# A change to a kernel

A Trainium2 kernel in Tile for eight cores. Each change is traced through the code before it is run; then its result is given, and at the end why.

## The inputs

From the reference program:

~~~python
D_MODEL = 1024
BATCH = 1
SEQ = 256
DEPTH = 2
DN_HEADS = 8
DN_DK = 128
DN_DV = 128
DN_CONV = 4
DN_CHUNK = 64
SB_HEADS = 8
SB_DH = 64
SB_BLOCK = 128
D_FF = 3584
N_EXPERTS = 8
TOP_K = 2
MOE_BLOCK = 128
EPS = 1e-6
N_DENSE = (DEPTH + 1) // 2
N_MOE = DEPTH // 2
N_BRANCH = 2
DN_QK = DN_HEADS * DN_DK
DN_V = DN_HEADS * DN_DV
SB_W = SB_HEADS * SB_DH
_WIDTHS = (2 * DN_QK + DN_V, DN_V, DN_HEADS, DN_HEADS, SB_W, SB_W, SB_W, N_BRANCH * D_MODEL)
IN_COLS = sum(_WIDTHS)
SPLIT_AT = tuple(int(s) for s in np.cumsum(_WIDTHS)[:-1])
kernel_name = "hybrid_deltanet_stickbreaking_moe_adaln"
_drawn_inputs = setup_float32
def setup_float32(seed: int = 0) -> dict:
    key = jax.random.key(0)
    ks = jax.random.split(key, 26)
    f32 = jnp.float32
    def nrm(k, shape, scale):
        return jax.random.normal(k, shape, f32) * scale
    L = DEPTH
    dt = jnp.exp(jax.random.uniform(ks[9], (L, DN_HEADS), f32, math.log(1e-3), math.log(1e-1)))
    return {
        "x": nrm(ks[0], (BATCH, SEQ, D_MODEL), 1.0),
        "c": nrm(ks[1], (BATCH, D_MODEL), 1.0),
        "ada_w": nrm(ks[2], (L, D_MODEL, 6 * D_MODEL), 0.5 * D_MODEL ** -0.5),
        "ada_b": nrm(ks[3], (L, 6 * D_MODEL), 0.02),
        "norm_mix": 1.0 + nrm(ks[4], (L, D_MODEL), 0.05),
        "norm_ffn": 1.0 + nrm(ks[5], (L, D_MODEL), 0.05),
        "w_in": nrm(ks[6], (L, D_MODEL, IN_COLS), D_MODEL ** -0.5),
        "conv_w": nrm(ks[7], (L, DN_CONV, 2 * DN_QK + DN_V), DN_CONV ** -0.5),
        "dn_a_log": jnp.log(jax.random.uniform(ks[8], (L, DN_HEADS), f32, 1.0, 16.0)),
        "dn_dt_bias": dt + jnp.log(-jnp.expm1(-dt)),
        "dn_out_norm": 1.0 + nrm(ks[10], (L, DN_DV), 0.05),
        "w_up_dn": nrm(ks[11], (L, DN_V, D_MODEL), DN_V ** -0.5),
        "w_up_sb": nrm(ks[12], (L, SB_W, D_MODEL), SB_W ** -0.5),
        "w_out": nrm(ks[13], (L, D_MODEL, D_MODEL), D_MODEL ** -0.5),
        "ffn_w1": nrm(ks[14], (N_DENSE, D_MODEL, D_FF), D_MODEL ** -0.5),
        "ffn_w3": nrm(ks[15], (N_DENSE, D_MODEL, D_FF), D_MODEL ** -0.5),
        "ffn_w2": nrm(ks[16], (N_DENSE, D_FF, D_MODEL), D_FF ** -0.5),
        "router_w": nrm(ks[17], (N_MOE, D_MODEL, N_EXPERTS), D_MODEL ** -0.5),
        "router_b": nrm(ks[18], (N_MOE, N_EXPERTS), 0.01),
        "moe_w1": nrm(ks[19], (N_MOE, N_EXPERTS, D_MODEL, D_FF), D_MODEL ** -0.5),
        "moe_w3": nrm(ks[20], (N_MOE, N_EXPERTS, D_MODEL, D_FF), D_MODEL ** -0.5),
        "moe_w2": nrm(ks[21], (N_MOE, N_EXPERTS, D_FF, D_MODEL), D_FF ** -0.5),
        "final_norm": 1.0 + nrm(ks[22], (D_MODEL,), 0.05),
    }
def setup_float32(seed=0):
    import zlib
    import numpy as np
    out = dict(_drawn_inputs(seed))
    spreads = {}
    factors = {'norm_mix': 2.989, 'dn_out_norm': 5.083, 'router_b': 32.734, 'norm_ffn': 4.529}
    for name, (base, spread) in spreads.items():
        noise = np.random.default_rng([zlib.crc32(name.encode()), seed]).standard_normal(out[name].shape)
        drawn = base * np.exp(spread * noise) if base else spread * noise
        out[name] = __import__('jax').numpy.asarray(drawn.astype(out[name].dtype))
    for name, factor in factors.items():
        out[name] = (out[name] * factor).astype(out[name].dtype)
    return out
def setup_inputs():
    return {k: jnp.asarray(v).astype(jnp.bfloat16) for k, v in setup_float32(0).items()}
~~~

## The kernel

This version passes the check below. Parts that the changes do not touch are left out, as marked.

~~~python
import numpy as np
import concourse.bass as bass
from concourse import mybir
ALL = ("core_a", "core_b", "hbm")
F32 = mybir.dt.float32
F16 = mybir.dt.float16
BF = mybir.dt.bfloat16
ALU = mybir.AluOpType
AF = mybir.ActivationFunctionType
AX = mybir.AxisListType
GROUPS = [list(range(8))]
EPS = 1e-6
LN_SET = "natural_log_exp_and_others"
SILU_SET = "silu_and_others"
NW = 962
C_K, C_Q, C_V, C_SV, C_BA, C_SQ, C_Z, C_GD, C_GS = 0, 128, 256, 384, 448, 450, 578, 706, 834
def input_shard_spec():
    return {
        "c": (None, ALL),
        "ada_w": (None, ALL, None),
        "norm_ffn": (None, ALL),
        "final_norm": (ALL,),
# ... lines 23 to 52 left out
T_ID, T_TRIU, T_TRILS, T_TRIUS, T_CAPQ, T_CAPLT, T_CAPL, T_IOTA, T_LV0 = range(9)
N_TAB = 15
def kernel(tc, ins, outs):
    nc = tc.nc
    pid = nc.partition_id()
    table = nc.inline_tensor(_tables())
    DEP = lambda cls: mybir.DependencyInfo(cls, mybir.DependencyReason.DATA)
    NOSYNC, SYNC = mybir.DependencyClass.NoSync, mybir.DependencyClass.Sync
    sb = tc.sbuf_pool(name="sb", bufs=1)
    sbw = tc.sbuf_pool(name="sbw", bufs=1)
    bigp = tc.sbuf_pool(name="big", bufs=1)
    psp = tc.psum_pool(name="psp", bufs=1)
    with sb as sb, sbw as sbw, bigp as big, psp as psp:
        rot = {"banks": list(range(8)), "i": 0}
        def bank(b, dt=F32):
            return psp.tile([128, 512 if dt == F32 else 1024], dt, name=f"ps{b}", tag=f"ps{b}")
        def ps(dt=F32):
            rot["i"] += 1
            return bank(rot["banks"][rot["i"] % len(rot["banks"])], dt)
        def S(shape, dt, name, tag=None):
            return sb.tile(shape, dt, name=name, tag=tag or name)
        CH = 8192
        A0, A1 = 14 * CH, 20 * CH
        reg = {"next": A0, "off": {}, "on": True}
        SZ = {F32: 4, F16: 2, BF: 2}
        def WO(shape, dt, name, tag=None, bufs=1):
            return sbw.tile(shape, dt, name=name, tag=tag or name, bufs=bufs)
        def RX(shape, name):
            t = sbw.tile([128, 8 * 258], F16, name=name, tag="rx", bufs=3)
            return t[0:shape[0], 0:8 * shape[2]].rearrange("p (r f) -> p r f", r=8)
        def W(shape, dt, name, bufs=1):
            if not reg["on"]:
                return WO(shape, dt, name)
            if name == "X" and name not in reg["off"]:
                reg["off"]["X"] = reg["next"]
                reg["next"] += 3072
            if name not in reg["off"]:
                size = (int(np.prod(shape[1:])) * SZ[dt] + 31) // 32 * 32
                reg["off"][name] = reg["next"]
                reg["next"] += size * bufs
                assert reg["next"] <= A1, (name, reg["next"] - A1)
            return big.tile(shape, dt, name=name, tag="A_" + name, offset=reg["off"][name], bufs=bufs)
        phase = {"pre": None, "insts": []}
        def act_phase(set_name):
            pre = nc.scalar.preload_act_table_set(set_name)
            for i in phase["insts"]:
                tc.add_manual_dep(pre.ins, i.ins.name, DEP(NOSYNC), reason="table order")
            phase["pre"], phase["insts"] = pre, []
        def act(out, in_, func, **kw):
            i = nc.scalar.activation(out, in_, func, **kw)
            if phase["pre"] is not None:
                tc.add_manual_dep(i.ins, phase["pre"].ins.name, DEP(NOSYNC), reason="table order")
            phase["insts"].append(i)
            return i
        act_phase(LN_SET)
        def bt(shape, dt, name, off):
            return big.tile(shape, dt, name=name, offset=off)
        w_in = [big.tile([128, 8, NW], BF, name=f"w_in{l}", tag="w_in", offset=12 * CH, bufs=1) for l in range(1)]
        f1 = bt([128, 8, 448], BF, "f1", 6 * CH)
        f3 = bt([128, 8, 448], BF, "f3", 6 * CH + 7168)
        f2 = bt([112, 4, 1024], BF, "f2", 6 * CH + 14336)
        ada = [bt([128, 6144], BF, "ada0", 9 * CH), bt([128, 6144], BF, "ada1", 9 * CH + 12288)]
        tab = S([128, N_TAB, 128], F16, "tab")
        tsrc = table[:].rearrange("p (n f) -> p n f", f=128)
        nc.scalar.dma_start(out=tab[:, 0:2, :], in_=tsrc[:, 0:2, :])
        cT = S([128, 1], BF, "cT")
        nc.sync.dma_start(out=cT[:], in_=ins["c"][:, :].rearrange("o p -> p o"))
        nc.sync.dma_start(out=ada[0][:, 0:2048], in_=ins["ada_w"][0, :, 0:2048])
        xf = big.tile([128, 2, 1024], BF, name="xf", offset=A0)
        reg["next"] += 4096
        nc.sync.dma_start(out=xf[:], in_=ins["x"][0].rearrange("(t p) d -> p t d", p=128))
        V_AB, V_CW, V_NM, V_NF, V_FN, V_ON, V_ABA, V_NMA = 0, 12, 36, 38, 40, 41, 43, 59
        NV = 67
        vrow = S([NV, 128], BF, "vrow")
        nc.scalar.dma_start(out=vrow[V_ABA:V_ABA + 16, :], in_=ins["ada_b"][0, 0:2048].rearrange("(r c) -> r c", c=128))
        nc.scalar.dma_start(out=vrow[V_NMA:V_NMA + 8, :], in_=ins["norm_mix"][0].rearrange("(r c) -> r c", c=128))
        nc.scalar.dma_start(out=vrow[12:36, :], in_=ins["conv_w"].rearrange("l i (s c) -> (l i s) c", s=3)[:, bass.ds(pid * 128, 128)])
        nc.scalar.dma_start(out=vrow[0:12, :], in_=ins["ada_b"].rearrange("l (s c) -> (l s) c", s=6)[:, bass.ds(pid * 128, 128)])
        nc.scalar.dma_start(out=vrow[36:38, :], in_=ins["norm_mix"][:, bass.ds(pid * 128, 128)])
        nc.scalar.dma_start(out=vrow[38:40, :], in_=ins["norm_ffn"][:, :])
        nc.scalar.dma_start(out=vrow[40:41, :], in_=ins["final_norm"][:].unsqueeze(0))
        nc.scalar.dma_start(out=vrow[41:43, :], in_=ins["dn_out_norm"][:, :])
        alog = S([128, 2], BF, "alog")
        nc.scalar.dma_start(out=alog[:], in_=ins["dn_a_log"][:, :].rearrange("l o -> o l").broadcast_to([128, 2]))
        dtb = S([128, 2], BF, "dtb")
        nc.scalar.dma_start(out=dtb[:], in_=ins["dn_dt_bias"][:, :].rearrange("l o -> o l").broadcast_to([128, 2]))
        xb = S([128, 2, 128], BF, "xb")
        nc.scalar.dma_start(out=xb[:], in_=ins["x"][0].rearrange("(t p) d -> p t d", p=128)[:, :, bass.ds(pid * 128, 128)])
        nc.scalar.dma_start(out=tab[:, 2:N_TAB, :], in_=tsrc[:, 2:N_TAB, :])
        rbb = S([128, 8], BF, "rbb")
        nc.scalar.dma_start(out=rbb[:], in_=ins["router_b"][:, :].broadcast_to([128, 8]))
        rw = S([128, 8], BF, "rw")
        nc.scalar.dma_start(out=rw[:], in_=ins["router_w"][0])
        wba = [S([128, 8, 16], BF, f"wba{l}", "wba") for l in range(1)]
        def load_w_in(l):
            src = ins["w_in"][l].rearrange("(k p) c -> p k c", p=128)
            if l:
                w_in.append(big.tile([128, 8, NW], BF, name=f"w_in{l}", tag="w_in", offset=12 * CH, bufs=1))
            t = w_in[l]
            o = pid * 128
            for dst, base in ((C_K, 1024), (C_Q, 0), (C_V, 2048)):
                nc.sync.dma_start(out=t[:, :, dst:dst + 128], in_=src[:, :, bass.ds(o + base, 128)])
            wb = wba[0] if l == 0 else S([128, 8, 16], BF, "wba1", "wba")
            nc.sync.dma_start(out=wb[:], in_=src[:, :, 4096:4112])
            h = pid * 64
            for dst, base in ((C_SV, 4112 + 1024), (C_SQ, 4112), (C_SQ + 64, 4112 + 512)):
                nc.sync.dma_start(out=t[:, :, dst:dst + 64], in_=src[:, :, bass.ds(h + base, 64)])
            for dst, base in ((C_Z, 3072), (C_GD, 5648), (C_GS, 6672)):
                nc.sync.dma_start(out=t[:, :, dst:dst + 128], in_=src[:, :, bass.ds(o + base, 128)])
            nc.vector.tensor_copy(t[:, :, C_BA:C_BA + 2], wb[:].rearrange("p k (a h) -> p k a h", a=2)[:, :, :, bass.ds(pid, 1)].rearrange("p k a h -> p k (a h)"))
        load_w_in(0)
        nc.sync.dma_start(out=ada[0][:, 2048:6144], in_=ins["ada_w"][0, :, 2048:6144])
        wud, wus, wo = [], [], []
        def load_up(l):
            a = S([128, 8, 128], BF, f"wud{l}", "wud")
            nc.sync.dma_start(out=a[:], in_=ins["w_up_dn"][l].rearrange("(k p) c -> p k c", p=128))
            b = S([64, 8, 128], BF, f"wus{l}", "wus")
            nc.sync.dma_start(out=b[:], in_=ins["w_up_sb"][l].rearrange("(k p) c -> p k c", p=64))
            c = S([128, 8, 128], BF, f"wo{l}", "wo")
            nc.sync.dma_start(out=c[:], in_=ins["w_out"][l].rearrange("(k p) c -> p k c", p=128))
            wud.append(a), wus.append(b), wo.append(c)
        load_up(0)
        nc.sync.dma_start(out=ada[1][:], in_=ins["ada_w"][1])
        nc.sync.dma_start(out=f1[:], in_=ins["ffn_w1"][0].rearrange("(k p) c -> p k c", p=128))
        nc.sync.dma_start(out=f3[:], in_=ins["ffn_w3"][0].rearrange("(k p) c -> p k c", p=128))
        nc.sync.dma_start(out=f2[:], in_=ins["ffn_w2"][0].rearrange("(k p) c -> p k c", p=112))
        def load_moe():
            for i in range(7):
                for j, (lst, nm) in enumerate(((m1, "moe_w1"), (m3, "moe_w3"))):
                    t = bt([128, 8, 512], BF, f"{nm}_{i}", (2 * i + j) * CH)
                    nc.sync.dma_start(out=t[:], in_=ins[nm][0, 0].rearrange("(k p) c -> p k c", p=128)[:, :, i * 512:(i + 1) * 512])
                    lst.append(t)
        def load_w2(i):
            t = bt([128, 4, 1024], BF, f"moe_w2_{i}", (14 + i if i < 6 else 0) * CH)
            nc.sync.dma_start(out=t[:], in_=ins["moe_w2"][0, 0].rearrange("(k p) c -> p k c", p=128)[:, i * 4:(i + 1) * 4, :])
            m2.append(t)
        m1, m3, m2 = [], [], []
        T = lambda n: tab[:, n, :]
        id16 = T(T_ID)
        idbf = S([128, 128], BF, "idbf")
# ... lines 193 to 195 left out
        triu = S([128, 128], F32, "triu")
        nc.vector.tensor_copy(triu[:], T(T_TRIU))
        trils = S([128, 128], F32, "trils")
        nc.vector.tensor_copy(trils[:], T(T_TRILS))
        ones32 = S([128, 128], F32, "ones32")
        nc.vector.memset(ones32[:], 1.0)
        onesbf = S([128, 128], BF, "onesbf")
# ... lines 203 to 205 left out
        nc.vector.memset(epsc[:, 1:2], EPS * 128.0)
        mhalf = S([128, 2], F32, "mhalf")
        nc.vector.memset(mhalf[:], -0.5)
        pv = ps(BF)
        nc.tensor.transpose(pv[:, 0:NV], vrow[:], idbf[0:NV, 0:NV])
        vec = S([128, NV], F32, "vec")
        nc.vector.tensor_copy(vec[:], pv[:, 0:NV])
        sumw = S([128, 2, 3], F32, "sumw")
# ... lines 214 to 218 left out
        def build_diag(l):
            for i in range(12):
                nc.vector.tensor_scalar(diag[l][:, i, :], idbf[:], vec[:, V_CW + 12 * l + i:V_CW + 12 * l + i + 1], None, op0=ALU.mult)
        px = ps(BF)
        for t in range(2):
            nc.tensor.transpose(px[:, 128 * t:128 * t + 128], xb[:, t, :], idbf[:])
        xs = S([128, 256], F32, "xs")
        nc.vector.tensor_copy(xs[:], px[:, 0:256])
        cact = S([128, 2], F16, "cact")
        c32 = S([128, 1], F32, "c32")
        cc_ = S([128, 1], F32, "cc_")
# ... lines 230 to 237 left out
        def bcast(out, in_, pattern, kind="repeat"):
            with tc.collective(replica_groups=GROUPS, shared_outs=[out], sems=1) as cc:
                inc = cc.remote_dma_broadcast_einops(out, in_, remote_sem=cc.sems[0], **{kind: pattern})
                cc.wait_inc(cc.sems[0], inc, acquire=[out])
# ... lines 242 to 258 left out
        wsc = S([128, 4], F32, "wsc")
        def make_wsc(l, which):
            nrm = V_NM + l if which == 0 else V_NF + l
            s = 1 if which == 0 else 4
            nc.vector.scalar_tensor_tensor(wsc[:, 2 * l + which:2 * l + which + 1], mods[l][:, s:s + 1], 1.0, vec[:, nrm:nrm + 1], op0=ALU.add, op1=ALU.mult)
# ... lines 264 to 267 left out
        pad = ps()
        for j in range(2):
            for r in range(8):
                o = 2 * (8 * j + r)
                nc.tensor.matmul(pad[:, o:o + 2], ada[0][:, j * 1024 + r * 128:j * 1024 + r * 128 + 128], cact[:], start=True, stop=True)
        snda = S([128, 16], F32, "snda")
        nc.vector.reduce_sum(snda[:], pad[:, 0:32].rearrange("p (n e) -> p n e", e=2), axis=AX.X)
        rcva = S([128, 8, 16], F32, "rcva")
        bcast(rcva[:], snda[:], "R p f -> S p R f")
        ssq = S([128, 2], F32, "ssq")
        for t in range(2):
            junk = W([128, 1024], BF, "X")
            act(junk[:], xf[:, t, :], AF.Square, accum_out=ssq[:, t:t + 1])
        reda = S([128, 16], F32, "reda")
        nc.vector.reduce_sum(reda[:], rcva[:].rearrange("p r n -> p n r"), axis=AX.X)
        nc.vector.tensor_tensor(reda[:], reda[:], vec[:, V_ABA:V_ABA + 16], ALU.add)
        wsa = S([128, 8], F32, "wsa")
        nc.vector.scalar_tensor_tensor(wsa[:], reda[:, 8:16], 1.0, vec[:, V_NMA:V_NMA + 8], op0=ALU.add, op1=ALU.mult)
        ha0 = sbw.tile([128, 8 * 258], F16, name="ha0", tag="rx", bufs=3)[:].rearrange("p (r f) -> p r f", r=8)
        hl0 = sbw.tile([128, 8 * 258], F16, name="hl0", tag="rx", bufs=3)[:].rearrange("p (r f) -> p r f", r=8)
        nc.vector.tensor_copy(ha0[:, :, 256:257].rearrange("p r o -> p (r o)"), reda[:, 0:8])
        for k in range(8):
# ... lines 290 to 292 left out
            else:
                act(ha0[:, k, 0:256], xk_, AF.Copy, scale=wsa[:, k:k + 1])
            nc.vector.scalar_tensor_tensor(hl0[:, k, 0:256], xk_, wsa[:, k:k + 1], ha0[:, k, 0:256], op0=ALU.mult, op1=ALU.subtract)
        def stats_part(n_extra=0, extra=None):
            sq = WO([128, 256], F32, "dg")
            act(sq[:], xs[:], AF.Square)
            p = ps()
            for t in range(2):
                nc.tensor.matmul(p[:, t:t + 1], sq[:, 128 * t:128 * t + 128], ones32[:, 0:1], start=True, stop=True)
            if extra:
                extra(p)
            st = WO([128, 2 + n_extra], F32, f"sts{n_extra}")
            nc.vector.tensor_copy(st[:], p[:, 0:2 + n_extra])
            sa = WO([128, 8, 2 + n_extra], F32, f"sta{n_extra}")
            return st, sa
        def bcast2(out, in_, sa, st):
            with tc.collective(replica_groups=GROUPS, shared_outs=[out, sa], sems=2) as cc:
                i0 = cc.remote_dma_broadcast_einops(out, in_, remote_sem=cc.sems[0], repeat="R p f -> S p R f")
                i1 = cc.remote_dma_broadcast_einops(sa, st, remote_sem=cc.sems[1], repeat="R p f -> S p R f")
                cc.wait_inc(cc.sems[1], i1, acquire=[sa])
                cc.wait_inc(cc.sems[0], i0, acquire=[out])
        def stats_sum(sa, n):
            red = WO([128, n], F32, f"str{n}")
            nc.vector.reduce_sum(red[:], sa[:].rearrange("p r n -> p n r"), axis=AX.X)
            return red
        def send_h(l, which):
            pay = WO([128, 258], F16, "pay")
            i = 2 * l + which
            nc.vector.tensor_scalar(pay[:, 0:256], xs[:], wsc[:, i:i + 1], None, op0=ALU.mult)
            s = 0 if which == 0 else 3
            nc.vector.tensor_copy(pay[:, 256:258], mods[l][:, s:s + 1].to_broadcast([128, 2]))
            st, sa = stats_part()
            ha = RX([128, 8, 258], "ha")
            bcast2(ha[:], pay[:], sa[:], st[:])
            return ha, stats_sum(sa, 2)
        def mk_rb(red):
            p = ps()
            for t in range(2):
                nc.tensor.matmul(p[:, 128 * t:128 * t + 128], red[:, t:t + 1].to_broadcast([128, 128]), id32[:], start=True, stop=True)
            rb = WO([128, 256], F32, "rb")
            act(rb[:], p[:, 0:256], AF.Ln, scale=1.0 / 1024, bias=epsc[:, 0:1])
            act(rb[:], rb[:], AF.Exp, scale=-0.5)
            return rb
        def weave(main, fill, have):
            debt = 0.0
            for gap in main:
                if isinstance(gap, str):
                    while gap not in have:
                        next(fill)
                    continue
                debt += gap or 0.0
                while debt > 0:
                    try:
                        debt -= next(fill) or 0.0
                    except StopIteration:
                        break
            for _ in fill:
                pass
        def rotator(banks):
            st = {"i": -1}
            def nxt(dt=F32):
                st["i"] += 1
                return bank(banks[st["i"] % len(banks)], dt)
            return nxt
        def mixer(l, hook=None):
# ... lines 358 to 361 left out
                ha, red = send_h(l, 0)
                hl = None
            rb = mk_rb(red)
            w = w_in[l]
            psm, psf = rotator(range(8)), rotator([4, 5, 6, 7])
            def proj(c0, n, alloc):
                p = alloc()
                for k in range(8):
                    nc.tensor.matmul(p[0:n, 0:257], w[:, k, c0:c0 + n], ha[:, k, 0:257], start=(k == 0), stop=(k == 7 and hl is None))
                    yield 0.14
                    if hl is not None:
                        nc.tensor.matmul(p[0:n, 0:256], w[:, k, c0:c0 + n], hl[:, k, 0:256], start=False, stop=(k == 7))
                        yield 0.14
                return p
            def run(g):
                try:
                    while True:
                        next(g)
                except StopIteration as e:
                    return e.value
            def conv_pre(p, s):
                P = W([128, 260], F16, f"P{s}")
                sh = W([128, 1], F32, f"shw{s}")
                nc.vector.tensor_tensor(P[:, 3:259], p[:, 0:256], rb[:], ALU.mult)
                nc.vector.tensor_scalar(P[:, 0:3], p[:, 256:257].to_broadcast([128, 3]), -1.0, None, op0=ALU.mult)
                nc.vector.tensor_tensor(sh[:], p[:, 256:257], sumw[:, l, s:s + 1], ALU.mult)
                return P, sh
            def conv_mm(P, s):
                p2 = psm()
                for i in range(4):
                    nc.tensor.matmul(p2[:, 0:256], diag[l][:, 3 * i + s, :], P[:, i:i + 256], start=(i == 0), stop=(i == 3))
                return p2
            def sig(dst, src):
                act(dst, src, AF.Exp, scale=-1.0)
                act(dst, dst, AF.Ln, bias=1.0)
                act(dst, dst, AF.Exp, scale=-1.0)
            def conv_post(p2, sh, nm, dt):
                xc = W([128, 256], F32, "xc" + nm)
                nc.vector.tensor_scalar(xc[:], p2[:, 0:256], sh[:, 0:1], -40.0, op0=ALU.add, op1=ALU.max)
                sg = W([128, 256], F32, "sg" + nm)
                sig(sg[:], xc[:])
                o = W([128, 256], dt, nm + "S")
                nc.vector.tensor_tensor(o[:], xc[:], sg[:], ALU.mult)
                return o
            pba = run(proj(C_SV, 66, psm))
            pk = run(proj(C_K, 128, psm))
            t66 = W([66, 256], F32, "sgv")
            nc.vector.tensor_tensor(t66[:], pba[0:66, 0:256], rb[0:66, :], ALU.mult)
            shb_ = W([66, 1], F32, "shb_")
            nc.vector.tensor_copy(shb_[:], pba[0:66, 256:257])
            act(t66[:], t66[:], AF.Identity, bias=shb_[:, 0:1])
            Pk, shk = conv_pre(pk, 1)
            pt = psm()
            for t in range(2):
                nc.tensor.transpose(pt[:, 66 * t:66 * t + 66], t66[:, 128 * t:128 * t + 128], id32[0:66, 0:66])
# ... lines 417 to 434 left out
            E = W([128, 8], F32, "E")
# ... lines 436 to 446 left out
            G = W([128, 2], F32, "G")
            nc.vector.tensor_copy(G[:], pGB[:, 256:258])
            X = W([128, 2, 128], F32, "X")
# ... lines 450 to 458 left out
            D = X
# ... lines 460 to 465 left out
            LT = W([128, 2, 128], F16, "LT")
            nc.vector.tensor_tensor(LT[:].rearrange("p t f -> p (t f)"), pkk[:, 0:256], D[:].rearrange("p t f -> p (t f)"), ALU.mult)
            LTm = W([128, 7, 2, 128], F16, "LTm")
            def mask(lv, eng):
                eng.tensor_tensor(LTm[:, lv], LT[:], T(T_LV0 + lv).unsqueeze(1).broadcast_to([128, 2, 128]), ALU.mult)
# ... lines 471 to 480 left out
            def main():
                for lv in range(7):
# ... lines 483 to 485 left out
                    A = W([128, 2, 128], F16, "A")
# ... lines 487 to 503 left out
                    for t in range(2):
                        TU = W([128, 2, 128], F16, f"TU{t}", 2)
# ... lines 506 to 549 left out
                ot = W([128, 256], F32, "kS")
                nc.vector.tensor_tensor(ot[:], po[:, 0:256], out["zs"][:], ALU.mult)
                oT = W([128, 256], F16, "oT")
                nc.vector.tensor_tensor(oT[:], ot[:], ro[:], ALU.mult)
                yield 0.2
                oa = RX([128, 8, 256], "oa")
                bcast(oa[:], oT[:], "R p f -> S p R f")
                out["oa"] = oa
            gz = W([128, 3, 256], F32, "gz")
            sgz = W([128, 3, 256], F32, "sgz")
            def gate_pre(j, p):
                shz = W([128, 1], F32, f"shz{j}")
                nc.vector.tensor_copy(shz[:], p[:, 256:257])
                nc.vector.tensor_tensor(gz[:, j, :], p[:, 0:256], rb[:], ALU.mult)
                nc.vector.tensor_scalar(gz[:, j, :], gz[:, j, :], shz[:, 0:1], -40.0, op0=ALU.add, op1=ALU.max)
            def fill():
# ... lines 566 to 607 left out
                QK = W([128, 2, 128], F16, "QK")
# ... lines 609 to 699 left out
            md = W([128, 256], F32, "xck")
            nc.vector.tensor_tensor(md[:], sgz[:, 1, :], pyd[:, 0:256], ALU.mult)
            mm = W([128, 256], F16, "vS")
            nc.vector.tensor_tensor(mm[:], md[:], out["ms"][:], ALU.add)
            ma = RX([128, 8, 256], "ma")
            bcast(ma[:], mm[:], "R p f -> S p R f")
            pw = ps()
            for k in range(8):
                nc.tensor.matmul(pw[:, 0:256], wo[l][:, k, :], ma[:, k, :], start=(k == 0), stop=(k == 7))
            nc.vector.scalar_tensor_tensor(xs[:], pw[:, 0:256], mods[l][:, 2:3], xs[:], op0=ALU.mult, op1=ALU.add)
        def reduce_scatter(part, l):
            rcv = RX([128, 8, 256], "rcv")
            bcast(rcv[:], part[:], "R p S f -> S p R f", "rearrange")
            p = ps()
            for r in range(8):
                nc.tensor.matmul(p[:, 0:256], id16, rcv[:, r, :], start=(r == 0), stop=(r == 7))
            nc.vector.scalar_tensor_tensor(xs[:], p[:, 0:256], mods[l][:, 5:6], xs[:], op0=ALU.mult, op1=ALU.add)
        def ffn():
# ... lines 718 to 739 left out
            for d in range(0, 8, 2):
# ... lines 741 to 744 left out
                if d % 4 == 0:
                    nc.vector.tensor_copy(part[:, d:d + 2, :].rearrange("p a f -> p (a f)"), p[:])
                else:
                    act(part[:, d:d + 2, :].rearrange("p a f -> p (a f)"), p[:], AF.Copy)
            reduce_scatter(part, 0)
        def moe(sh2_all):
            reg["on"] = False
            rw32 = WO([128, 8], F32, "rw32")
            nc.vector.tensor_copy(rw32[:], rw[:])
# ... lines 754 to 764 left out
            def extra(p):
                for t in range(2):
                    nc.tensor.matmul(p[:, 2 + 8 * t:10 + 8 * t], hr[:, 128 * t:128 * t + 128], rw32[:], start=True, stop=True)
                rws = WO([128, 8], F32, "rws")
                nc.vector.tensor_scalar(rws[:], rw32[:], mods[1][:, 3:4], None, op0=ALU.mult)
                nc.tensor.matmul(p[:, 18:26], ones32[:], rws[:], start=True, stop=True)
            st, sa = stats_part(24, extra)
            bcast2(hBx, hb[:], sa[:], st[:])
            red = stats_sum(sa, 26)
            rinv = WO([128, 2], F32, "rinv")
            act(rinv[:], red[:, 0:2], AF.Ln, scale=1.0 / 1024, bias=epsc[:, 0:1])
            act(rinv[:], rinv[:], AF.Exp, scale=-0.5)
# ... lines 777 to 827 left out
            hs = sbw.tile([128, 8 * 258], BF, name="hs", tag="rx", bufs=3)[:, 0:2048].rearrange("p (r f) -> p r f", r=8)
# ... lines 829 to 850 left out
            shp = nc.tensor.shape_register(0)
            nc.tensor.move_shape([shp], [[(1, nreg)]])
            hids = {}
            def w2_mm(i):
                for d in range(8):
                    nc.tensor.matmul(po[d // 2][:, 256 * (d % 2):256 * (d % 2) + 256].shape_from_register(shp), m2[i // 4][:, i % 4, 128 * d:128 * d + 128], hids[i][:].shape_from_register(shp), start=(i == 0 and d % 2 == 0), stop=(i == 27 and d % 2 == 1))
            for i in range(28):
                p = pp2[i % 3]
                for j, mw in enumerate((m1, m3)):
                    for k in range(8):
                        nc.tensor.matmul(p[:, 256 * j:256 * j + 256].shape_from_register(shp), mw[i // 4][:, k, 128 * (i % 4):128 * (i % 4) + 128], hs[:, k, :].shape_from_register(shp), start=(k == 0), stop=(k == 7))
                g1 = WO([128, 256], F32, "mg1")
                act(g1[:], p[:, 0:256], AF.Silu)
                hd = sb.tile([128, 256], BF, name=f"mhid{i % 4}", tag=f"mhid{i % 4}")
                nc.vector.tensor_tensor(hd[:], g1[:], p[:, 256:512], ALU.mult)
                hids[i] = hd
                if i == 4:
                    load_w2(6)
                if i >= 2:
                    w2_mm(i - 2)
            w2_mm(26)
            w2_mm(27)
            rot["banks"] = [4, 5, 6, 7]
            part = bt([128, 8, 256], F16, "partm", 2 * CH)
            oe = bt([128, 8, 256], F16, "oe", 3 * CH)
# ... lines 876 to 927 left out
        def hook0(alloc):
            yield from ada_part([(0, s) for s in range(2, 6)] + [(1, s) for s in range(6)], "b", alloc)
            make_wsc(0, 1)
            make_wsc(1, 0)
            make_wsc(1, 1)
        mixer(0, hook0)
        load_w_in(1)
        load_up(1)
        ffn()
        act_phase(LN_SET)
        load_moe()
        mixer(1)
        for i in range(6):
            load_w2(i)
        sh2_all = S([128, 8, 1], F32, "sh2a")
        shs = S([128, 1], F32, "shs")
        nc.vector.tensor_copy(shs[:], mods[1][:, 3:4])
# ... lines 945 to 948 left out
~~~

## The check

Each version is built for the chip and then run in the instruction-level simulator with its race detector on. The run must end, and the outputs must be finite and agree with the reference within bounds. A version can fail by a data race, a semaphore race, a deadlock, NaN or inf, wrong values, a read of memory that it has not written, or a refusal by the build. The simulator fills memory that was never written with NaN and refuses most reads of bytes that still belong to an earlier tile. Tile gives a tile its slot at its first write; tiles of one tag take their slots in the order in which the code first writes them, while other ready work may be reordered; a deadlock over slots is found when the kernel is built. The race detector takes semaphore waits and drains, with what follows from them, as order. Queue order serves between TensorE's matmuls and transposes, except in the row-tile case below; on another engine it does not order a compute instruction's write after an earlier compute instruction's read, whatever the distance. It also counts as data races, when nothing orders them, two engines on one PSUM bank and 32-partition quadrant, reads included; two matmuls from different row tiles of one tiling mode into one bank and quadrant; and two Pool instructions in which different Q7 cores both read or both write the same 16 partitions, the cores being counted from each operand's start partition. A wait on an engine's compute instruction covers its earlier compute instructions. Most reads of SBUF or PSUM bytes last written under another tensor's name are refused, padding included.

## Change 1, to the kernel above

~~~diff
--- before.py
+++ after.py
@@ -62,7 +62,7 @@
     sbw = tc.sbuf_pool(name="sbw", bufs=1)
     bigp = tc.sbuf_pool(name="big", bufs=1)
     psp = tc.psum_pool(name="psp", bufs=1)
-    with sb as sb, sbw as sbw, bigp as big, psp as psp:
+    with sb as sb, sbw as sbw, bigp as big, psp as psp, tc.manual_schedule(engines={mybir.EngineType.SP}):
         rot = {"banks": list(range(8)), "i": 0}
         def bank(b, dt=F32):
             return psp.tile([128, 512 if dt == F32 else 1024], dt, name=f"ps{b}", tag=f"ps{b}")
@@ -112,81 +112,99 @@
         f3 = bt([128, 8, 448], BF, "f3", 6 * CH + 7168)
         f2 = bt([112, 4, 1024], BF, "f2", 6 * CH + 14336)
         ada = [bt([128, 6144], BF, "ada0", 9 * CH), bt([128, 6144], BF, "ada1", 9 * CH + 12288)]
+        def ld(out, in_, gate=None):
+            i = nc.sync.dma_start(out=out, in_=in_)
+            if gate is not None:
+                tc.add_manual_dep(i.ins, gate.ins.name, DEP(SYNC), reason="paced load")
+            return i
         tab = S([128, N_TAB, 128], F16, "tab")
         tsrc = table[:].rearrange("p (n f) -> p n f", f=128)
         nc.scalar.dma_start(out=tab[:, 0:2, :], in_=tsrc[:, 0:2, :])
         cT = S([128, 1], BF, "cT")
-        nc.sync.dma_start(out=cT[:], in_=ins["c"][:, :].rearrange("o p -> p o"))
-        nc.sync.dma_start(out=ada[0][:, 0:2048], in_=ins["ada_w"][0, :, 0:2048])
+        ld(cT[:], ins["c"][:, :].rearrange("o p -> p o"))
+        ld(ada[0][:, 0:2048], ins["ada_w"][0, :, 0:2048])
         xf = big.tile([128, 2, 1024], BF, name="xf", offset=A0)
         reg["next"] += 4096
-        nc.sync.dma_start(out=xf[:], in_=ins["x"][0].rearrange("(t p) d -> p t d", p=128))
-        V_AB, V_CW, V_NM, V_NF, V_FN, V_ON, V_ABA, V_NMA = 0, 12, 36, 38, 40, 41, 43, 59
-        NV = 67
+        ld(xf[:], ins["x"][0].rearrange("(t p) d -> p t d", p=128))
+        V_AB, V_CW, V_NM, V_NF, V_FN, V_ON = 0, 12, 36, 38, 40, 41
+        NV = 43
+        vrowa = S([24, 128], BF, "vrowa")
+        nc.scalar.dma_start(out=vrowa[0:16, :], in_=ins["ada_b"][0, 0:2048].rearrange("(r c) -> r c", c=128))
+        nc.scalar.dma_start(out=vrowa[16:24, :], in_=ins["norm_mix"][0].rearrange("(r c) -> r c", c=128))
         vrow = S([NV, 128], BF, "vrow")
-        nc.scalar.dma_start(out=vrow[V_ABA:V_ABA + 16, :], in_=ins["ada_b"][0, 0:2048].rearrange("(r c) -> r c", c=128))
-        nc.scalar.dma_start(out=vrow[V_NMA:V_NMA + 8, :], in_=ins["norm_mix"][0].rearrange("(r c) -> r c", c=128))
-        nc.scalar.dma_start(out=vrow[12:36, :], in_=ins["conv_w"].rearrange("l i (s c) -> (l i s) c", s=3)[:, bass.ds(pid * 128, 128)])
-        nc.scalar.dma_start(out=vrow[0:12, :], in_=ins["ada_b"].rearrange("l (s c) -> (l s) c", s=6)[:, bass.ds(pid * 128, 128)])
-        nc.scalar.dma_start(out=vrow[36:38, :], in_=ins["norm_mix"][:, bass.ds(pid * 128, 128)])
-        nc.scalar.dma_start(out=vrow[38:40, :], in_=ins["norm_ffn"][:, :])
-        nc.scalar.dma_start(out=vrow[40:41, :], in_=ins["final_norm"][:].unsqueeze(0))
-        nc.scalar.dma_start(out=vrow[41:43, :], in_=ins["dn_out_norm"][:, :])
+        nc.gpsimd.dma_start(out=vrow[12:36, :], in_=ins["conv_w"].rearrange("l i (s c) -> (l i s) c", s=3)[:, bass.ds(pid * 128, 128)])
+        nc.gpsimd.dma_start(out=vrow[0:12, :], in_=ins["ada_b"].rearrange("l (s c) -> (l s) c", s=6)[:, bass.ds(pid * 128, 128)])
+        nc.gpsimd.dma_start(out=vrow[36:38, :], in_=ins["norm_mix"][:, bass.ds(pid * 128, 128)])
+        nc.gpsimd.dma_start(out=vrow[38:40, :], in_=ins["norm_ffn"][:, :])
+        nc.gpsimd.dma_start(out=vrow[40:41, :], in_=ins["final_norm"][:].unsqueeze(0))
+        nc.gpsimd.dma_start(out=vrow[41:43, :], in_=ins["dn_out_norm"][:, :])
         alog = S([128, 2], BF, "alog")
-        nc.scalar.dma_start(out=alog[:], in_=ins["dn_a_log"][:, :].rearrange("l o -> o l").broadcast_to([128, 2]))
+        nc.gpsimd.dma_start(out=alog[:], in_=ins["dn_a_log"][:, :].rearrange("l o -> o l").broadcast_to([128, 2]))
         dtb = S([128, 2], BF, "dtb")
-        nc.scalar.dma_start(out=dtb[:], in_=ins["dn_dt_bias"][:, :].rearrange("l o -> o l").broadcast_to([128, 2]))
-        xb = S([128, 2, 128], BF, "xb")
-        nc.scalar.dma_start(out=xb[:], in_=ins["x"][0].rearrange("(t p) d -> p t d", p=128)[:, :, bass.ds(pid * 128, 128)])
-        nc.scalar.dma_start(out=tab[:, 2:N_TAB, :], in_=tsrc[:, 2:N_TAB, :])
-        rbb = S([128, 8], BF, "rbb")
-        nc.scalar.dma_start(out=rbb[:], in_=ins["router_b"][:, :].broadcast_to([128, 8]))
-        rw = S([128, 8], BF, "rw")
-        nc.scalar.dma_start(out=rw[:], in_=ins["router_w"][0])
-        wba = [S([128, 8, 16], BF, f"wba{l}", "wba") for l in range(1)]
-        def load_w_in(l):
+        nc.gpsimd.dma_start(out=dtb[:], in_=ins["dn_dt_bias"][:, :].rearrange("l o -> o l").broadcast_to([128, 2]))
+        def w_in_dmas(l, gate=None):
             src = ins["w_in"][l].rearrange("(k p) c -> p k c", p=128)
             if l:
                 w_in.append(big.tile([128, 8, NW], BF, name=f"w_in{l}", tag="w_in", offset=12 * CH, bufs=1))
             t = w_in[l]
-            o = pid * 128
-            for dst, base in ((C_K, 1024), (C_Q, 0), (C_V, 2048)):
-                nc.sync.dma_start(out=t[:, :, dst:dst + 128], in_=src[:, :, bass.ds(o + base, 128)])
-            wb = wba[0] if l == 0 else S([128, 8, 16], BF, "wba1", "wba")
-            nc.sync.dma_start(out=wb[:], in_=src[:, :, 4096:4112])
-            h = pid * 64
-            for dst, base in ((C_SV, 4112 + 1024), (C_SQ, 4112), (C_SQ + 64, 4112 + 512)):
-                nc.sync.dma_start(out=t[:, :, dst:dst + 64], in_=src[:, :, bass.ds(h + base, 64)])
-            for dst, base in ((C_Z, 3072), (C_GD, 5648), (C_GS, 6672)):
-                nc.sync.dma_start(out=t[:, :, dst:dst + 128], in_=src[:, :, bass.ds(o + base, 128)])
-            nc.vector.tensor_copy(t[:, :, C_BA:C_BA + 2], wb[:].rearrange("p k (a h) -> p k a h", a=2)[:, :, :, bass.ds(pid, 1)].rearrange("p k a h -> p k (a h)"))
-        load_w_in(0)
-        nc.sync.dma_start(out=ada[0][:, 2048:6144], in_=ins["ada_w"][0, :, 2048:6144])
+            wb = S([128, 8, 16], BF, f"wba{l}", "wba")
+            o, h = pid * 128, pid * 64
+            seq = [(C_K, 128, o + 1024), None, (C_SV, 64, h + 4112 + 1024), (C_Q, 128, o), (C_V, 128, o + 2048),
+                   (C_SQ, 64, h + 4112), (C_SQ + 64, 64, h + 4112 + 512), (C_Z, 128, o + 3072),
+                   (C_GD, 128, o + 5648), (C_GS, 128, o + 6672)]
+            def one(e):
+                def go(gate=None):
+                    if e is None:
+                        ld(wb[:], src[:, :, 4096:4112], gate)
+                        nc.gpsimd.tensor_copy(t[:, :, C_BA:C_BA + 2], wb[:].rearrange("p k (a h) -> p k a h", a=2)[:, :, :, bass.ds(pid, 1)].rearrange("p k a h -> p k (a h)"))
+                    else:
+                        ld(t[:, :, e[0]:e[0] + e[1]], src[:, :, bass.ds(e[2], e[1])], gate)
+                return go
+            return [one(e) for e in seq]
         wud, wus, wo = [], [], []
-        def load_up(l):
-            a = S([128, 8, 128], BF, f"wud{l}", "wud")
-            nc.sync.dma_start(out=a[:], in_=ins["w_up_dn"][l].rearrange("(k p) c -> p k c", p=128))
-            b = S([64, 8, 128], BF, f"wus{l}", "wus")
-            nc.sync.dma_start(out=b[:], in_=ins["w_up_sb"][l].rearrange("(k p) c -> p k c", p=64))
-            c = S([128, 8, 128], BF, f"wo{l}", "wo")
-            nc.sync.dma_start(out=c[:], in_=ins["w_out"][l].rearrange("(k p) c -> p k c", p=128))
-            wud.append(a), wus.append(b), wo.append(c)
-        load_up(0)
-        nc.sync.dma_start(out=ada[1][:], in_=ins["ada_w"][1])
-        nc.sync.dma_start(out=f1[:], in_=ins["ffn_w1"][0].rearrange("(k p) c -> p k c", p=128))
-        nc.sync.dma_start(out=f3[:], in_=ins["ffn_w3"][0].rearrange("(k p) c -> p k c", p=128))
-        nc.sync.dma_start(out=f2[:], in_=ins["ffn_w2"][0].rearrange("(k p) c -> p k c", p=112))
-        def load_moe():
+        def up_dmas(l):
+            def a(gate=None):
+                t = S([128, 8, 128], BF, f"wud{l}", "wud")
+                ld(t[:], ins["w_up_dn"][l].rearrange("(k p) c -> p k c", p=128), gate)
+                wud.append(t)
+            def b(gate=None):
+                t = S([64, 8, 128], BF, f"wus{l}", "wus")
+                ld(t[:], ins["w_up_sb"][l].rearrange("(k p) c -> p k c", p=64), gate)
+                wus.append(t)
+            def c(gate=None):
+                t = S([128, 8, 128], BF, f"wo{l}", "wo")
+                ld(t[:], ins["w_out"][l].rearrange("(k p) c -> p k c", p=128), gate)
+                wo.append(t)
+            return [b, a, c]
+        m1, m3, m2 = [], [], []
+        def moe_dmas():
+            r = []
             for i in range(7):
                 for j, (lst, nm) in enumerate(((m1, "moe_w1"), (m3, "moe_w3"))):
-                    t = bt([128, 8, 512], BF, f"{nm}_{i}", (2 * i + j) * CH)
-                    nc.sync.dma_start(out=t[:], in_=ins[nm][0, 0].rearrange("(k p) c -> p k c", p=128)[:, :, i * 512:(i + 1) * 512])
-                    lst.append(t)
-        def load_w2(i):
-            t = bt([128, 4, 1024], BF, f"moe_w2_{i}", (14 + i if i < 6 else 0) * CH)
-            nc.sync.dma_start(out=t[:], in_=ins["moe_w2"][0, 0].rearrange("(k p) c -> p k c", p=128)[:, i * 4:(i + 1) * 4, :])
-            m2.append(t)
-        m1, m3, m2 = [], [], []
+                    for h in range(2):
+                        def go(gate=None, i=i, j=j, lst=lst, nm=nm, h=h):
+                            if h == 0:
+                                lst.append(bt([128, 8, 512], BF, f"{nm}_{i}", (2 * i + j) * CH))
+                            ld(lst[i][:, 4 * h:4 * h + 4, :], ins[nm][0, 0].rearrange("(k p) c -> p k c", p=128)[:, 4 * h:4 * h + 4, i * 512:(i + 1) * 512], gate)
+                        r.append(go)
+            return r
+        def w2_dmas():
+            r = []
+            for i in range(7):
+                for h in range(2):
+                    def go(gate=None, i=i, h=h):
+                        if h == 0:
+                            m2.append(bt([128, 4, 1024], BF, f"moe_w2_{i}", (14 + i if i < 6 else 0) * CH))
+                        ld(m2[i][:, 2 * h:2 * h + 2, :], ins["moe_w2"][0, 0].rearrange("(k p) c -> p k c", p=128)[:, i * 4 + 2 * h:i * 4 + 2 * h + 2, :], gate)
+                    r.append(go)
+            return r
+        bulk = []
+        def pump(n, gate=None):
+            for _ in range(min(n, len(bulk))):
+                bulk.pop(0)(gate)
+        w0 = w_in_dmas(0)
+        for g in w0[:3]:
+            g()
         T = lambda n: tab[:, n, :]
         id16 = T(T_ID)
         idbf = S([128, 128], BF, "idbf")
@@ -206,6 +224,10 @@
         nc.vector.memset(epsc[:, 1:2], EPS * 128.0)
         mhalf = S([128, 2], F32, "mhalf")
         nc.vector.memset(mhalf[:], -0.5)
+        pva = ps(BF)
+        nc.tensor.transpose(pva[:, 0:24], vrowa[:], idbf[0:24, 0:24])
+        veca = S([128, 24], F32, "veca")
+        nc.vector.tensor_copy(veca[:], pva[:, 0:24])
         pv = ps(BF)
         nc.tensor.transpose(pv[:, 0:NV], vrow[:], idbf[0:NV, 0:NV])
         vec = S([128, NV], F32, "vec")
@@ -219,11 +241,10 @@
         def build_diag(l):
             for i in range(12):
                 nc.vector.tensor_scalar(diag[l][:, i, :], idbf[:], vec[:, V_CW + 12 * l + i:V_CW + 12 * l + i + 1], None, op0=ALU.mult)
-        px = ps(BF)
-        for t in range(2):
-            nc.tensor.transpose(px[:, 128 * t:128 * t + 128], xb[:, t, :], idbf[:])
+        xb = S([128, 2, 128], BF, "xb")
+        rbb = S([128, 8], BF, "rbb")
+        rw = S([128, 8], BF, "rw")
         xs = S([128, 256], F32, "xs")
-        nc.vector.tensor_copy(xs[:], px[:, 0:256])
         cact = S([128, 2], F16, "cact")
         c32 = S([128, 1], F32, "c32")
         cc_ = S([128, 1], F32, "cc_")
@@ -271,18 +292,34 @@
                 o = 2 * (8 * j + r)
                 nc.tensor.matmul(pad[:, o:o + 2], ada[0][:, j * 1024 + r * 128:j * 1024 + r * 128 + 128], cact[:], start=True, stop=True)
         snda = S([128, 16], F32, "snda")
-        nc.vector.reduce_sum(snda[:], pad[:, 0:32].rearrange("p (n e) -> p n e", e=2), axis=AX.X)
+        g_snda = nc.vector.reduce_sum(snda[:], pad[:, 0:32].rearrange("p (n e) -> p n e", e=2), axis=AX.X)
         rcva = S([128, 8, 16], F32, "rcva")
         bcast(rcva[:], snda[:], "R p f -> S p R f")
+        ld(tab[:, 2:N_TAB, :], tsrc[:, 2:N_TAB, :], g_snda)
+        for g in w0[3:5]:
+            g(g_snda)
+        ld(xb[:], ins["x"][0].rearrange("(t p) d -> p t d", p=128)[:, :, bass.ds(pid * 128, 128)], g_snda)
+        for g in w0[5:]:
+            g(g_snda)
+        ld(ada[0][:, 2048:6144], ins["ada_w"][0, :, 2048:6144], g_snda)
+        ld(ada[1][:], ins["ada_w"][1], g_snda)
+        ld(rbb[:], ins["router_b"][:, :].broadcast_to([128, 8]))
+        ld(rw[:], ins["router_w"][0])
+        for g in up_dmas(0):
+            g()
+        ld(f1[:], ins["ffn_w1"][0].rearrange("(k p) c -> p k c", p=128))
+        ld(f3[:], ins["ffn_w3"][0].rearrange("(k p) c -> p k c", p=128))
+        ld(f2[:], ins["ffn_w2"][0].rearrange("(k p) c -> p k c", p=112))
+        bulk += moe_dmas()
         ssq = S([128, 2], F32, "ssq")
         for t in range(2):
             junk = W([128, 1024], BF, "X")
             act(junk[:], xf[:, t, :], AF.Square, accum_out=ssq[:, t:t + 1])
         reda = S([128, 16], F32, "reda")
         nc.vector.reduce_sum(reda[:], rcva[:].rearrange("p r n -> p n r"), axis=AX.X)
-        nc.vector.tensor_tensor(reda[:], reda[:], vec[:, V_ABA:V_ABA + 16], ALU.add)
+        nc.vector.tensor_tensor(reda[:], reda[:], veca[:, 0:16], ALU.add)
         wsa = S([128, 8], F32, "wsa")
-        nc.vector.scalar_tensor_tensor(wsa[:], reda[:, 8:16], 1.0, vec[:, V_NMA:V_NMA + 8], op0=ALU.add, op1=ALU.mult)
+        nc.vector.scalar_tensor_tensor(wsa[:], reda[:, 8:16], 1.0, veca[:, 16:24], op0=ALU.add, op1=ALU.mult)
         ha0 = sbw.tile([128, 8 * 258], F16, name="ha0", tag="rx", bufs=3)[:].rearrange("p (r f) -> p r f", r=8)
         hl0 = sbw.tile([128, 8 * 258], F16, name="hl0", tag="rx", bufs=3)[:].rearrange("p (r f) -> p r f", r=8)
         nc.vector.tensor_copy(ha0[:, :, 256:257].rearrange("p r o -> p (r o)"), reda[:, 0:8])
@@ -293,6 +330,7 @@
             else:
                 act(ha0[:, k, 0:256], xk_, AF.Copy, scale=wsa[:, k:k + 1])
             nc.vector.scalar_tensor_tensor(hl0[:, k, 0:256], xk_, wsa[:, k:k + 1], ha0[:, k, 0:256], op0=ALU.mult, op1=ALU.subtract)
+        gates = {}
         def stats_part(n_extra=0, extra=None):
             sq = WO([128, 256], F32, "dg")
             act(sq[:], xs[:], AF.Square)
@@ -302,7 +340,7 @@
             if extra:
                 extra(p)
             st = WO([128, 2 + n_extra], F32, f"sts{n_extra}")
-            nc.vector.tensor_copy(st[:], p[:, 0:2 + n_extra])
+            gates["st"] = nc.vector.tensor_copy(st[:], p[:, 0:2 + n_extra])
             sa = WO([128, 8, 2 + n_extra], F32, f"sta{n_extra}")
             return st, sa
         def bcast2(out, in_, sa, st):
@@ -324,6 +362,7 @@
             st, sa = stats_part()
             ha = RX([128, 8, 258], "ha")
             bcast2(ha[:], pay[:], sa[:], st[:])
+            paced(l, which)
             return ha, stats_sum(sa, 2)
         def mk_rb(red):
             p = ps()
@@ -333,6 +372,16 @@
             act(rb[:], p[:, 0:256], AF.Ln, scale=1.0 / 1024, bias=epsc[:, 0:1])
             act(rb[:], rb[:], AF.Exp, scale=-0.5)
             return rb
+        def paced(l, which):
+            g = gates["st"]
+            if (l, which) == (0, 1):
+                bulk[0:0] = w_in_dmas(1)
+                pump(10, g)
+                pump(1, g)
+            elif (l, which) == (1, 0):
+                for f in up_dmas(1):
+                    f(g)
+                pump(12, g)
         def weave(main, fill, have):
             debt = 0.0
             for gap in main:
@@ -362,6 +411,11 @@
                 ha, red = send_h(l, 0)
                 hl = None
             rb = mk_rb(red)
+            if l == 0:
+                px = ps(BF)
+                for t in range(2):
+                    nc.tensor.transpose(px[:, 128 * t:128 * t + 128], xb[:, t, :], idbf[:])
+                nc.vector.tensor_copy(xs[:], px[:, 0:256])
             w = w_in[l]
             psm, psf = rotator(range(8)), rotator([4, 5, 6, 7])
             def proj(c0, n, alloc):
@@ -403,14 +457,14 @@
                 o = W([128, 256], dt, nm + "S")
                 nc.vector.tensor_tensor(o[:], xc[:], sg[:], ALU.mult)
                 return o
+            pk = run(proj(C_K, 128, psm))
             pba = run(proj(C_SV, 66, psm))
-            pk = run(proj(C_K, 128, psm))
+            Pk, shk = conv_pre(pk, 1)
             t66 = W([66, 256], F32, "sgv")
             nc.vector.tensor_tensor(t66[:], pba[0:66, 0:256], rb[0:66, :], ALU.mult)
             shb_ = W([66, 1], F32, "shb_")
             nc.vector.tensor_copy(shb_[:], pba[0:66, 256:257])
             act(t66[:], t66[:], AF.Identity, bias=shb_[:, 0:1])
-            Pk, shk = conv_pre(pk, 1)
             pt = psm()
             for t in range(2):
                 nc.tensor.transpose(pt[:, 66 * t:66 * t + 66], t66[:, 128 * t:128 * t + 128], id32[0:66, 0:66])
@@ -550,10 +604,11 @@
                 ot = W([128, 256], F32, "kS")
                 nc.vector.tensor_tensor(ot[:], po[:, 0:256], out["zs"][:], ALU.mult)
                 oT = W([128, 256], F16, "oT")
-                nc.vector.tensor_tensor(oT[:], ot[:], ro[:], ALU.mult)
+                g = nc.vector.tensor_tensor(oT[:], ot[:], ro[:], ALU.mult)
                 yield 0.2
                 oa = RX([128, 8, 256], "oa")
                 bcast(oa[:], oT[:], "R p f -> S p R f")
+                pump(1, g)
                 out["oa"] = oa
             gz = W([128, 3, 256], F32, "gz")
             sgz = W([128, 3, 256], F32, "sgz")
@@ -700,9 +755,10 @@
             md = W([128, 256], F32, "xck")
             nc.vector.tensor_tensor(md[:], sgz[:, 1, :], pyd[:, 0:256], ALU.mult)
             mm = W([128, 256], F16, "vS")
-            nc.vector.tensor_tensor(mm[:], md[:], out["ms"][:], ALU.add)
+            g = nc.vector.tensor_tensor(mm[:], md[:], out["ms"][:], ALU.add)
             ma = RX([128, 8, 256], "ma")
             bcast(ma[:], mm[:], "R p f -> S p R f")
+            pump(1, g)
             pw = ps()
             for k in range(8):
                 nc.tensor.matmul(pw[:, 0:256], wo[l][:, k, :], ma[:, k, :], start=(k == 0), stop=(k == 7))
@@ -745,8 +801,9 @@
                 if d % 4 == 0:
                     nc.vector.tensor_copy(part[:, d:d + 2, :].rearrange("p a f -> p (a f)"), p[:])
                 else:
-                    act(part[:, d:d + 2, :].rearrange("p a f -> p (a f)"), p[:], AF.Copy)
+                    gp = act(part[:, d:d + 2, :].rearrange("p a f -> p (a f)"), p[:], AF.Copy)
             reduce_scatter(part, 0)
+            pump(1, gp)
         def moe(sh2_all):
             reg["on"] = False
             rw32 = WO([128, 8], F32, "rw32")
@@ -770,6 +827,10 @@
                 nc.tensor.matmul(p[:, 18:26], ones32[:], rws[:], start=True, stop=True)
             st, sa = stats_part(24, extra)
             bcast2(hBx, hb[:], sa[:], st[:])
+            w2b = w2_dmas()
+            bulk[0:0] = w2b[0:4]
+            bulk.extend(w2b[4:12])
+            pump(len(bulk), gates["st"])
             red = stats_sum(sa, 26)
             rinv = WO([128, 2], F32, "rinv")
             act(rinv[:], red[:, 0:2], AF.Ln, scale=1.0 / 1024, bias=epsc[:, 0:1])
@@ -851,9 +912,11 @@
             shp = nc.tensor.shape_register(0)
             nc.tensor.move_shape([shp], [[(1, nreg)]])
             hids = {}
+            LAG = 12
+            hq = [S([128, 4, 256], BF, f"hq{i}", t) for i, t in enumerate(("wud", "wus", "wo"))]
             def w2_mm(i):
                 for d in range(8):
-                    nc.tensor.matmul(po[d // 2][:, 256 * (d % 2):256 * (d % 2) + 256].shape_from_register(shp), m2[i // 4][:, i % 4, 128 * d:128 * d + 128], hids[i][:].shape_from_register(shp), start=(i == 0 and d % 2 == 0), stop=(i == 27 and d % 2 == 1))
+                    nc.tensor.matmul(po[d // 2][:, 256 * (d % 2):256 * (d % 2) + 256].shape_from_register(shp), m2[i // 4][:, i % 4, 128 * d:128 * d + 128], hids[i].shape_from_register(shp), start=(i == 0 and d % 2 == 0), stop=(i == 27 and d % 2 == 1))
             for i in range(28):
                 p = pp2[i % 3]
                 for j, mw in enumerate((m1, m3)):
@@ -861,15 +924,19 @@
                         nc.tensor.matmul(p[:, 256 * j:256 * j + 256].shape_from_register(shp), mw[i // 4][:, k, 128 * (i % 4):128 * (i % 4) + 128], hs[:, k, :].shape_from_register(shp), start=(k == 0), stop=(k == 7))
                 g1 = WO([128, 256], F32, "mg1")
                 act(g1[:], p[:, 0:256], AF.Silu)
-                hd = sb.tile([128, 256], BF, name=f"mhid{i % 4}", tag=f"mhid{i % 4}")
-                nc.vector.tensor_tensor(hd[:], g1[:], p[:, 256:512], ALU.mult)
+                if i % 16 < 12:
+                    hd = hq[i % 16 // 4][:, i % 4, :]
+                else:
+                    hd = sb.tile([128, 256], BF, name=f"mhid{i % 4}", tag=f"mhid{i % 4}")[:]
+                nc.vector.tensor_tensor(hd, g1[:], p[:, 256:512], ALU.mult)
                 hids[i] = hd
                 if i == 4:
-                    load_w2(6)
-                if i >= 2:
-                    w2_mm(i - 2)
-            w2_mm(26)
-            w2_mm(27)
+                    for g in w2b[12:]:
+                        g()
+                if i >= LAG:
+                    w2_mm(i - LAG)
+            for i in range(28 - LAG, 28):
+                w2_mm(i)
             rot["banks"] = [4, 5, 6, 7]
             part = bt([128, 8, 256], F16, "partm", 2 * CH)
             oe = bt([128, 8, 256], F16, "oe", 3 * CH)
@@ -931,14 +998,9 @@
             make_wsc(1, 0)
             make_wsc(1, 1)
         mixer(0, hook0)
-        load_w_in(1)
-        load_up(1)
         ffn()
         act_phase(LN_SET)
-        load_moe()
         mixer(1)
-        for i in range(6):
-            load_w2(i)
         sh2_all = S([128, 8, 1], F32, "sh2a")
         shs = S([128, 1], F32, "shs")
         nc.vector.tensor_copy(shs[:], mods[1][:, 3:4])
~~~

### Trace

1. Hunks in order.
- Context: adds `tc.manual_schedule(engines={mybir.EngineType.SP})`.
- Loads: `ld` wraps SP DMAs with an optional SYNC gate. `vrow` shrinks to 43 rows and gains `vrowa` [24,128]. Six `vrow` pieces, `alog` and `dtb` go to gpsimd. The loads of `xb`, `tab[:, 2:N_TAB, :]`, `rbb` and `rw` leave this place. `w_in`, up-projection, moe and w2 loads become closures; `bulk` and `pump` are added; three `w0` entries run.
- Vectors: `pva`/`veca` are added; `px` and the copy into `xs` leave.
- After the `rcva` broadcast: `tab[:, 2:N_TAB, :]`, the rest of `w0`, `xb`, `ada`, `rbb`, `rw`, up and ffn weights load, and `bulk` is filled. `reda`/`wsa` read `veca`.
- `gates["st"]`, `paced`, and the `px`/`xs` block placed in mixer 0. `pk` and `pba` swap order.
- `pump(1, ...)` after three collectives. In `moe` the w2 closures are pumped.
- Expert loop: LAG 2 becomes 12, with `hq` in tags wud, wus, wo.
- Tail: old load calls removed.

2. SP order. With SP held to code order, a gated DMA holds back those behind it. The first gate is `g_snda`, which needs `ada[0][:, 0:2048]`, `cT` and work derived from `cact`. Both loads precede the gated ones in the code. No cycle appears on the printed lines there; the builder's handling of `manual_schedule` is not printed.

3. `vrowa` and `veca`. Rows 0:16 come from `ada_b`, rows 16:24 from `norm_mix`: all 24 are written. `nc.tensor.transpose(pva[:, 0:24], vrowa[:], idbf[0:24, 0:24])` gives [128,24] in one BF bank, and `veca` is copied from it. Readers use 0:16 and 16:24, matching the former 43:59 and 59:67. For `vrow`, 0:12, 12:36, 36:38, 38:40, 40:41 and 41:43 cover 43 rows.

4. `tab`. Which entries have been written when each reader runs? The early load is `nc.scalar.dma_start(out=tab[:, 0:2, :], in_=tsrc[:, 0:2, :])`: entries 0 and 1 only. The constants are `T_ID, T_TRIU, T_TRILS, ... = range(9)`, so T_ID=0, T_TRIU=1, T_TRILS=2. After `idbf` the kernel keeps `nc.vector.tensor_copy(triu[:], T(T_TRIU))`, which reads entry 1 and is covered. Next comes `nc.vector.tensor_copy(trils[:], T(T_TRILS))`, which reads `tab[:, 2, :]`.

5. Does anything write entry 2 before that copy? Before the change, `nc.scalar.dma_start(out=tab[:, 2:N_TAB, :], ...)` stood ahead of it in the code. That line is removed. Its replacement, `ld(tab[:, 2:N_TAB, :], tsrc[:, 2:N_TAB, :], g_snda)`, stands after `bcast(rcva[:], snda[:], ...)`, far below the `trils` copy. No hunk touches the `triu`/`trils` lines: one hunk ends at `idbf`, the next begins at `epsc`. The omitted lines between lie outside the hunks and are the same in both versions; in the old version the early load already supplied entry 2.

6. Could the later load still land first? Dependencies follow the code's order, so the DMA is a write after the read by `trils` and is made to wait for it. It cannot feed the copy. The tile `tab` already has its slot from entries 0:2, so the read is of its own bytes, and these 128 × 128 F16 values on 128 partitions were never written. The simulator has NaN there. The copy itself is the first read of them.

7. Other moved names. `xb` is loaded before mixer 0 transposes it; `xs` is written there, and its printed readers (`send_h`, `stats_part`, the residual adds) come later. `rbb` and `rw` are read in `moe`. Columns C_BA of `w_in` are copied from `wba` by gpsimd SBUF to SBUF, which is legal for that engine.

8. Bulk, by hand. `moe_dmas` gives 28 closures, two per 8192-byte chunk. Mixer 0 pops 0 and 1 (chunk 0). `send_h(0, 1)`, if `ffn` calls it, inserts ten `w_in` closures, pops them, then pops 2; the end of `ffn` pops 3 (chunk 1). Mixer 1 pops 4 to 15 (chunks 2 to 7), then 16 and 17 (chunk 8). `moe` pops w2 0..3, moe 18 to 27 (chunks 9 to 13), then w2 4..11. Chunks 6 to 8 held f1, f3, f2, whose use ends with `ffn`. Chunks 9 to 11 held `ada`. Chunks 12 and 13 held `w_in1`, last used in mixer 1. The placement of `part` and the hidden tile in `ffn` is left out, so a clash with chunks 0 and 1 cannot be judged.

9. Lists. `h == 0` precedes `h == 1` in every pop, and i ascends, so `m1[i]`, `m3[i]` and `m2[i]` match their positions. w2 6 goes to chunk 0 at i=4, after `m1[0]` is last used at i=3.

10. LAG and `hq`. Trip 0 writes `hq[0][:, 0, :]`. Trip 12 writes `mhid0` and consumes `hids[0]`. Trip 16 rewrites `hq[0][:, 0, :]`, whose consumer ran at 12. Trip 27 writes place 11, whose earlier holder was consumed at 23. The tail consumes 16 to 27, all distinct places. Each `hq` is 2048 bytes per partition, like the weights whose tag it takes; those were last used in mixer 1.

11. Weighing. The missing write of `tab` entry 2 before the `trils` copy is certain on every schedule and is met very early, before the first broadcast is consumed. The possible slot clash in `ffn` is unseen. The forecast is a read of never-written memory; the same event could instead be reported as NaN on the way.

Verdict before the run: it reads memory that it has not written, or goes out of bounds (chance of passing: 3 in 100).

### Result

The version read memory that it had not written, or went out of bounds.

~~~text
concourse.bass_interp.WorkerFailure: Worker process crashed during simulation: 1 (exit code 1), 2 (exit code 1), 3 (exit code 1), 4 (exit code 1), 5 (exit code 1), 6 (exit code 1), 7 (exit code 1), 8 (exit code 1)
Worker 1 raised RuntimeError: Attempt to read data for sbuf tensor tab_123 (id: 12) accessed memory that's uninitialized
(The other workers' errors are in this exception's `raised`, and on stderr.)
~~~

## Trying a fix

Steps 4 to 6 found this fault: the refused `tab_123` (id 12) on worker 1 is `tab`, read at entry 2 by the `trils` copy. The repair must write entry 2 beforehand; widening the early load does that and keeps entries 3 onward behind `g_snda`.

~~~diff
--- before.py
+++ after.py
@@ -120,5 +120,5 @@
         tab = S([128, N_TAB, 128], F16, "tab")
         tsrc = table[:].rearrange("p (n f) -> p n f", f=128)
-        nc.scalar.dma_start(out=tab[:, 0:2, :], in_=tsrc[:, 0:2, :])
+        nc.scalar.dma_start(out=tab[:, 0:3, :], in_=tsrc[:, 0:3, :])
         cT = S([128, 1], BF, "cT")
         ld(cT[:], ins["c"][:, :].rearrange("o p -> p o"))
@@ -296,5 +296,5 @@
         rcva = S([128, 8, 16], F32, "rcva")
         bcast(rcva[:], snda[:], "R p f -> S p R f")
-        ld(tab[:, 2:N_TAB, :], tsrc[:, 2:N_TAB, :], g_snda)
+        ld(tab[:, 3:N_TAB, :], tsrc[:, 3:N_TAB, :], g_snda)
         for g in w0[3:5]:
             g(g_snda)
~~~

The early load now covers `T_ID`, `T_TRIU` and `T_TRILS`, and the two loads still write every entry of `tab` once, with no added tile or space. The printed readers of entries 3 onward stand in the mixer, after the gated load. What remains open is a left-out early reader of those entries, and a clash in `ffn` between its hidden or `part` tiles and the expert weights loaded earlier into chunks 0 and 1. Success is likely. Chance of passing: 77 in 100.

The patched version passed the check.

The run confirms the cause; it did not run on a chip, and the two hunks were not tested apart. The patch cures the fault: `trils` is copied from written values. It gives up the pacing of entry 2 alone, which no longer waits for `g_snda`; entries 3 onward keep their gate. The two risks in the forecast rested on left-out lines, and this check found neither.

## Why change 1 failed

The deciding rule is that Tile takes dependencies from the order of the code: a load written below a read becomes a write that waits for that read, and cannot feed it. Before the change the scalar-queue load of `tab[:, 2:N_TAB, :]` stood above the `trils` copy, so the copy waited for its data. A chip would be harmed too: `trils` would be made from whatever bytes SBUF held before (not run).

The trace in hindsight. The forecast was right, and steps 4 to 6 decided it. Only the last clause of step 5 is wrong: in the old version the early load wrote entries 0 and 1 alone, and entry 2 came from the scalar-queue load of `tab[:, 2:N_TAB, :]`, as that step says at its start. Recounted: `vrow` covers 43 rows; `moe_dmas` gives 7 × 2 × 2 = 28 closures; the pops run 2, 1, 1, 12, 2, then 10 left, if `ffn` calls `send_h(0, 1)`. LAG 12 reuses no place before its consumer. Step 8 left open that call and where the tiles of `ffn` are placed; step 2 left open the unprinted effect of `manual_schedule`. The patched version keeps those lines and passed, so neither is a fault that this check finds.

To carry over. When a change delays part of a table's load, list every reader of the delayed entries by index and check that each stands after the new load in the code, including setup copies that no hunk touches.
